# A change to a kernel

A Trainium2 kernel in raw Bass. Each change is traced through the code before it is run; then its result is given, and at the end why.

## The inputs

From the reference program:

~~~python
D_MODEL = 1024
BATCH = 1
SEQ = 256
DEPTH = 1
N_HEADS_A = 8
HEAD_DIM = 64
N_KV_GROUPS = 2
Q_PER_GROUP = N_HEADS_A // N_KV_GROUPS
D_ATTN = N_HEADS_A * HEAD_DIM
D_KV = N_KV_GROUPS * HEAD_DIM
CMP_BLOCK = 32
CMP_STRIDE = 16
CMP_HIDDEN = 256
SLC_BLOCK = 64
N_SELECT = 16
N_LOCAL = 2
WINDOW = 512
Q_CHUNK = 128
ATTN_SCALE = HEAD_DIM ** -0.5
NEG = -1e30
FORCE_SCORE = 1e4
D_RNN = D_MODEL
N_RNN_BLOCKS = 16
RNN_BLOCK = D_RNN // N_RNN_BLOCKS
CONV_WIDTH = 4
LRU_C = 8.0
D_FF = 4 * D_MODEL
EPS = 1e-6
IN_SIZES = (D_ATTN, D_KV, D_KV, D_KV, D_KV, D_KV, D_KV, N_HEADS_A * 3, D_RNN, D_RNN, D_MODEL, D_MODEL)
IN_SPLITS = tuple(int(v) for v in np.cumsum(IN_SIZES)[:-1])
D_IN = int(sum(IN_SIZES))
NA_HEADS = 8
NB_HEADS = 8
NB_KV_HEADS = 2
GRID_W = 64
NA_KH_MAX = 8
NA_KW = 16
WIN = 128
BLOCK = 128
ROPE_THETA = 10000.0
D_FF_2 = 2816
WIDTH_A = NA_HEADS * HEAD_DIM
WIDTH_BQ = NB_HEADS * HEAD_DIM
WIDTH_BKV = NB_KV_HEADS * HEAD_DIM
_drawn_inputs = setup_inputs
def setup_inputs(seed=0):
    out = dict(first_inputs(seed))
    for name, value in second_inputs(seed + 1).items():
        if name != "x":
            out[name + "_2"] = value
    return out
def setup_inputs(seed=0):
    import zlib
    import numpy as np
    out = dict(_drawn_inputs(seed))
    spreads = {}
    factors = {'norm1_w': 6.506,
     'cmp_pos_k': 8.0,
     'cmp_pos_v': 3.28,
     'conv_b': 3.733,
     'lru_b_a': 8.0,
     'lru_b_i': 8.0,
     'norm2_w': 2.992,
     'ffn1_norm_2': 6.591,
     'mix_norm_2': 8.0,
     'na_rpb_2': 6.469,
     'sink_logit_2': 8.0,
     'ffn2_norm_2': 7.382,
     'final_norm_2': 2.737}
    for name, (base, spread) in spreads.items():
        noise = np.random.default_rng([zlib.crc32(name.encode()), seed]).standard_normal(out[name].shape)
        drawn = base * np.exp(spread * noise) if base else spread * noise
        out[name] = __import__('jax').numpy.asarray(drawn.astype(out[name].dtype))
    for name, factor in factors.items():
        out[name] = (out[name] * factor).astype(out[name].dtype)
    return out
~~~

## The kernel

This version passes the check below. Parts that the changes do not touch are left out, as marked.

~~~python
from contextlib import ExitStack
import numpy as np
import concourse.bass as bass
from concourse import mybir
F32 = mybir.dt.float32
F32R = mybir.dt.float32r
ALU = mybir.AluOpType
ACT = mybir.ActivationFunctionType
AX_X = mybir.AxisListType.X
P = 128
T = 256
TT = T // P
D = 1024
KT = D // P
DH = 64
NH = 8
GR = 2
NC = 15
CH = 256
NPOS = 16
# ... lines 21 to 23 left out
QSCALE = -(DH ** -0.5)
# ... lines 25 to 27 left out
Q, KCVC, KSVS, KWVW, CK, CV, XR, GRP, GA, GB = 0, 2, 3, 4, 5, 7, 9, 13, 17, 21
# ... lines 29 to 33 left out
QB, KBVB, GA2, GB2 = QKV2 + 6, QKV2 + 8, QKV2 + 9, QKV2 + 13
# ... lines 35 to 39 left out
C_ID, C_TRIU, C_ZERO, C_CAUS, C_PERM, C_CMP, C_VALID, C_NA, C_COS, C_SIN, C_MHALF = (
    0, 128, 256, 384, 512, 640, 672, 674, 738, 994, 1250)
C_ALL = 1252
# ... lines 43 to 52 left out
    for tt in range(TT):
# ... lines 54 to 68 left out
def build(nc, a, out):
    ctx = ExitStack()
    with ctx:
        def sb(name, shape, dt=F32):
            return ctx.enter_context(nc.sbuf_tensor(name, shape, dt))
        def sem(name):
            return ctx.enter_context(nc.semaphore(name))
        raw = sb("raw", [P, R, PW])
        wh = sb("wh", [P, R, PW], F32R)
        wl = sb("wl", [P, R, PW], F32R)
        acth = sb("acth", [P, KT, T], F32R)
        actl = sb("actl", [P, KT, T], F32R)
        midh = sb("midh", [P, 6, T], F32R)
        midl = sb("midl", [P, 6, T], F32R)
        mrgh = sb("mrgh", [P, KT, T], F32R)
        mrgl = sb("mrgl", [P, KT, T], F32R)
        cst = sb("cst", [P, C_ALL])
        xt = sb("xt", [P, TT, D])
        xs = sb("xs", [P, TT, D])
        vec = sb("vec", [P, V_ALL])
        vrow = sb("vrow", [V_PK, P])
        prow = sb("prow", [V_ALL - V_PK, P])
        gwr = sb("gwr", [P, KT, 24])
        gwh = sb("gwh", [P, KT, 24], F32R)
# ... lines 93 to 98 stand in the diff
        small = sb("small", [P, 64])
        lru = sb("lru", [P, 12, KT])
        nmax = sb("nmax", [P, 3, 4])
        sums = sb("sums", [P, 3, 4])
        coef = sb("coef", [P, 3, 4])
        esink = sb("esink", [P, 3, 2])
        nsink = sb("nsink", [P, NH])
        arena = sb("arena", [P, 15600])
        def carve(at, *shape):
            n = int(np.prod(shape))
            v = arena[:, at:at + n]
            names = "abcd"[:len(shape)]
            if len(shape) == 1:
                return v
            return v.rearrange("p (%s) -> p %s" % (" ".join(names), " ".join(names)),
                               **{k: s for k, s in zip(names, shape)})
        xrp = carve(0, KT, T + CW - 1)
        xc = carve(2080, KT, T)
        igx = carve(4128, KT, T)
        gru = carve(6176, KT, T)
        qT = carve(8224, 4, T)
        ksd = carve(9248, GR, T)
        kwd = carve(9760, GR, T)
# ... lines 122 to 127 stand in the diff
        atok = carve(14368, TT, NH * DH)
        flat = carve(4128, 2, NPOS * 2 * NC)
        abuf = xs[:, :, :].rearrange("p t (k f) -> p (t k) f", f=T)
        gates = sb("gates", [P, TT, NH, 3])
        xsf = xs[:, :, :].rearrange("p t d -> p (t d)")
        vblk = xsf[:, 512:1024].rearrange("p (g r d) -> p g r d", g=GR, r=4)
        pc = xsf[:, 1024:1536].rearrange("p (t h n) -> p t h n", t=TT, h=NH)
        pcT = xsf[:, 1536:2048].rearrange("p (a q) -> p a q", q=P)
        kcd = sb("kcd", [P, GR, NC])
        thr = carve(9760, T)
        nth = carve(9760 + T, T)
        nab = carve(0, TT, NH, T)
        sga2 = carve(4096, KT, T)
        sgb2 = carve(6144, KT, T)
        nabr = carve(4096, TT, NH, T)
        qaT = carve(8192, 4, T)
        kaT = carve(9216, 4, T)
        va = carve(10240, TT, NH * DH)
        qbT = carve(11264, 4, T)
        kbT = carve(12288, T)
        kbd = carve(12544, GR, T)
        vb = carve(13056, TT, P)
        prob2 = carve(13312, TT, T)
# ... lines 151 to 156 stand in the diff
        ffa = xs[:, 0, 0:512]
        ffs = xs[:, 0, 512:1024]
        ps = [ctx.enter_context(nc.psum_tensor(f"ps{i}", [P, 512], F32)) for i in range(2)]
# ... lines 160 to 162 left out
        ident = cst[:, C_ID:C_ID + P]
# ... lines 164 to 181 left out
        act_chain = sem("act_chain")
# ... lines 183 to 201 left out
        kw_evac = sem("kw_evac")
        gw_hi = sem("gw_hi")
        gw_lo = sem("gw_lo")
# ... lines 205 to 211 stand in the diff
        sc_read = sem("sc_read")
        sc_shifted = sem("sc_shifted")
        sc_exped = sem("sc_exped")
# ... lines 215 to 218 left out
        oc_read = sem("oc_read")
# ... lines 220 to 256 left out
        kv_evac = sem("kv_evac")
# ... lines 258 to 287 left out
        def _(sp):
# ... lines 289 to 336 left out
            for tt in range(TT):
                sp.wait_ge(out_ready, tt + 1)
                sp.dma_start(out[0, tt * P:(tt + 1) * P, :], xs[:, tt, :]).then_inc(stored, 16)
            sp.wait_ge(stored, 16 * TT)
        @block.gpsimd
        def _(pool):
            pool.dma_start(cst[:, :], a["consts"]).then_inc(cst_loaded, 16)
# ... lines 344 to 367 left out
            def norm_root(r):
# ... lines 369 to 372 left out
                nc.gpsimd.tensor_scalar(var[:, :], ssq[:, :], 1.0 / D, EPS, ALU.mult, ALU.add).then_inc(pool_chain, 1)
                pool.wait_ge(pool_chain, r + 1)
                nc.gpsimd.tensor_tensor(rstd[:, :], var[:, :], cst[:, C_MHALF:C_MHALF + TT], ALU.pow).then_inc(rstd_ready, 1)
# ... lines 376 to 399 left out
        flath = mrgh[:, :, :].rearrange("p k t -> p (k t)")[:, 0:2 * NPOS * 2 * NC]
        flatl = mrgl[:, :, :].rearrange("p k t -> p (k t)")[:, 0:2 * NPOS * 2 * NC]
# ... lines 402 to 418 left out
        def _(pe):
            def split(n):
                pe.wait_ge(lo_ready, n + 1)
            def three(out_, lh, ll, rh, rl, start, stop, **kw):
                nc.tensor.matmul(out_, lh, rh, start=start, stop=False, **kw)
                nc.tensor.matmul(out_, lh, rl, start=False, stop=False, **kw)
                return nc.tensor.matmul(out_, ll, rh, start=False, stop=stop, **kw)
            def feature_tile(n, kt, c, out_, ah, al):
                h, l = pv(n, kt, wh), pv(n, kt, wl)
                for k in range(kt):
                    last = three(out_, h[:, k, c * P:(c + 1) * P], l[:, k, c * P:(c + 1) * P],
                                 ah[:, k, :], al[:, k, :], k == 0, k == kt - 1)
                return last
            def token_tile(n, c0, c1, tt, out_):
                h, l = pv(n, KT, wh), pv(n, KT, wl)
                s = slice(tt * P, (tt + 1) * P)
                for k in range(KT):
                    last = three(out_, acth[:, k, s], actl[:, k, s], h[:, k, c0:c1], l[:, k, c0:c1],
                                 k == 0, k == KT - 1)
                return last
# ... lines 439 to 448 left out
            def turn_tokens(j):
                for tt in range(TT):
                    pe.wait_ge(xs_ready, TT * j + tt + 1)
                    for k in range(KT):
                        b = ps[(6, 7, 0, 1)[k // 2]]
                        m = nc.tensor.transpose(b[:, (k % 2) * T + tt * P:(k % 2) * T + (tt + 1) * P],
                                                xs[:, tt, k * P:(k + 1) * P], ident)
                        if tt == TT - 1 and k % 2:
                            m.then_inc(xs_turned, 1)
            def seed():
                for b in range(4):
                    nc.tensor.matmul(acc4[:, b, :], cst[:, C_ZERO:C_ZERO + P], cst[:, 0:512], start=True, stop=False)
            pe.wait_ge(cst_loaded, 16)
            pe.wait_ge(vec_loaded, 16 * 12)
            nc.tensor.transpose(ps[2][:, 0:V_PK], vrow[:, :], cst[0:V_PK, C_ID:C_ID + V_PK])
            nc.tensor.transpose(ps[2][:, V_PK:V_ALL], prow[:, :],
                                cst[0:V_ALL - V_PK, C_ID:C_ID + V_ALL - V_PK]).then_inc(vec_turned, 1)
# ... lines 466 to 475 left out
                    m = nc.tensor.matmul(ps[3][:, e * T:(e + 1) * T], q[:, P:T], kd[b:b + DH, g, :], start=True, stop=True)
                m.then_inc(scored, 1)
            def head_turn(k):
# ... lines 479 to 484 stand in the diff
            def head_mix(k):
# ... lines 486 to 491 stand in the diff
                                     start=True, stop=True)
                    for kt in range(TT):
                        c = (2 + 2 * e + kt) * P
                        m = nc.tensor.matmul(ps[6][:, (2 + e) * DH:(3 + e) * DH], probT[:, c:c + P], vsw[:, kt, e, vs],
# ... lines 496 to 504 left out
            def free_bank(n):
                if n in (KCVC, KSVS):
                    pe.wait_ge(q_evac, n - 1)
                elif n == KWVW:
                    pe.wait_ge(flat_ready, 2)
                elif n == XR:
                    pe.wait_ge(ks_evac, 1)
                elif n == XR + 1:
                    pe.wait_ge(kw_evac, 1)
                elif XR + 2 <= n < UPA:
                    group = (n - 2 - XR) // 4
                    pe.wait_ge((xr_evac, gr_evac, ga_evac, gb_evac)[group], (n - 2 - XR) % 4 + 1)
# ... lines 517 to 558 stand in the diff
                                         start=c == 0, stop=c == 1)
                    for g in range(GR):
                        for c in range(2):
                            m = nc.tensor.matmul(ps[7][0:NC, 192 + DH * g:192 + DH * (g + 1)],
# ... lines 563 to 570 stand in the diff
                    b = DH * e
                    for tt in range(TT):
                        for t in range(4):
                            m = nc.tensor.matmul(ps[7][:, (tt * 4 + t) * NC:(tt * 4 + t + 1) * NC],
# ... lines 575 to 589 stand in the diff
                    for g in range(GR):
                        m = nc.tensor.matmul(ps[7][:, g * T:(g + 1) * T], pcT[:, tt * 2 + g, :],
                                             vblk[:, g, :, :].rearrange("p r d -> p (r d)"), start=True, stop=True)
                    m.then_inc(oc_done, 1)
                if XR + 4 <= n < XR + 4 + KT:
                    t = n - XR - 4
# ... lines 596 to 605 left out
                if n == GA + 1:
                    pe.wait_ge(normed, NH)
                    pe.wait_ge(oc_read, 2)
                    for k in range(4):
                        for tt in range(TT):
                            m = nc.tensor.transpose(ps[4 + k // 2][:, (k % 2) * T + tt * P:(k % 2) * T + (tt + 1) * P],
                                                    atok[:, tt, k * P:(k + 1) * P], ident)
# ... lines 613 to 700 left out
            def turn2_(k):
                pe.wait_ge(exped, NH + k + 1)
                pe.wait_ge(probT_ready, NH + k)
                for i in range(4):
                    tt, kt = i // 2, i % 2
                    m = nc.tensor.transpose(ps[3][:, i * P:(i + 1) * P], prob2[:, tt, kt * P:(kt + 1) * P], ident)
                m.then_inc(turned, 1)
            def mix2(k):
                pe.wait_ge(probT_ready, NH + k + 1)
                pe.wait_ge(normed, NH + k)
                if k == 0:
# ... lines 712 to 719 stand in the diff
                        c = (2 * tt + kt) * P
                        m = nc.tensor.matmul(ps[4][:, tt * DH:(tt + 1) * DH], probT2[:, c:c + P], vt[kt],
                                             start=kt == 0, stop=kt == 1)
# ... lines 723 to 733 left out
            def free_bank2(n):
                last = {QKV2 + 2: (qa_evac, 1), QKV2 + 3: (ka_evac, 1), QKV2 + 4: (va_evac, 1),
                        QKV2 + 5: (qa_evac, 2), QB: (ka_evac, 2), QB + 1: (va_evac, 2),
                        KBVB: (qb_evac, 1), GA2: (qb_evac, 2), GA2 + 1: (kv_evac, 1)}
                if n in last:
                    pe.wait_ge(*last[n])
                elif n >= GA2 + 2:
                    u = n - GA2 - 2
                    pe.wait_ge((ga_evac, gb_evac)[u // 4], 4 + u % 4 + 1)
            def turn_out(tok):
                for k in range(4):
                    for tt in range(TT):
                        m = nc.tensor.transpose(ps[5 + k // 2][:, (k % 2) * T + tt * P:(k % 2) * T + (tt + 1) * P],
                                                tok[:, tt, k * P:(k + 1) * P], ident)
                m.then_inc(atok_turned, 1)
            for n in range(QKV2, BRA):
                split(n)
                free_bank2(n)
                o = ps[n % 2]
# ... lines 753 to 761 stand in the diff
                        m.then_inc(panel_done, 1)
                    heads2(n, c)
                if n in (QB + 1, KBVB):
# ... lines 765 to 768 left out
                    nc.tensor.matmul(ps[7][:, :], cst[:, C_PERM:C_PERM + P],
                                     qbT[:, 2 * u:2 * u + 2, :].rearrange("p a t -> p (a t)"),
                                     start=True, stop=True).then_inc(rope_done, 1)
# ... lines 772 to 777 stand in the diff
                    pe.wait_ge(normed, 2 * NH)
                    turn_out(atok2)
                if n == GB2 + 3:
# ... lines 781 to 783 left out
            for br, (n0, ah, al) in enumerate(((BRA, midh, midl), (BRB, acth, actl))):
                pe.wait_ge(midl_ready, 2 + br)
                for u in range(2):
                    split(n0 + u)
                    for c in range(4):
                        if c % 2 == 0:
                            if br == 0 and u == 0:
                                pe.wait_ge(gb_evac, 8)
                            elif br == 0:
                                pe.wait_ge(upa_evac, 4 + c // 2 + 1)
                            elif u == 0:
# ... lines 795 to 797 left out
                        m = feature_tile(n0 + u, 4, c, ps[c // 2][:, (c % 2) * T:(c % 2 + 1) * T], ah, al)
# ... lines 799 to 802 left out
        def _(act):
            ac = [0]
            def link(ins):
                ac[0] += 1
                ins.then_inc(act_chain, 1)
                act.wait_ge(act_chain, ac[0])
            def hi(n):
# ... lines 810 to 812 left out
                nc.scalar.activation(wh[:, n % R, :], raw[:, n % R, :], ACT.Copy).then_inc(hi_ready, 1)
            def hi_in_loop(i, n):
                if n < END:
                    act.wait_ge(panel_loaded[n % R], i * 32 + 16 * (n // R + 1))
                    act.wait_ge(panel_done, i * 6 + (n - R + 1))
                    nc.scalar.activation(wh[:, n % R, :], raw[:, n % R, :], ACT.Copy).then_inc(hi_ready, 1)
            def square_sum(r):
# ... lines 820 to 823 left out
                nc.scalar.activation(xs[:, 0, :], xt[:, 0, :], ACT.Square, accum_out=ssq[:, 0:1]).then_inc(ssq_ready, 1)
            def norm_hi(j, v):
                if j == 0:
                    act.wait_ge(vec_ready, 1)
                for k in range(KT):
                    act.wait_ge(xs_turned, 4 * j + k // 2 + 1)
                    nc.scalar.activation(acth[:, k, :], ps[(6, 7, 0, 1)[k // 2]][:, (k % 2) * T:(k % 2 + 1) * T],
                                         ACT.Copy, scale=vcol(v, k)).then_inc(acth_ready, 1)
# ... lines 832 to 835 left out
            nc.scalar.activation(lru[:, 1, :], lru[:, 0, :], ACT.Exp, scale=-1.0).then_inc(exp_lam, 1)
            norm_hi(0, V_N1)
            act.wait_ge(small_loaded, 64)
            nc.scalar.activation(gwh[:, :, :], gwr[:, :, :], ACT.Copy).then_inc(gw_hi, 1)
            def done(n):
                act.wait_ge(panel_done, n + 1)
            def keys_values(b, kd, e, ev):
# ... lines 843 to 850 stand in the diff
                for i, (c0, c1) in enumerate(((0, P), (P, 2 * P), (2 * P, 4 * P), (4 * P, 6 * P))):
                    m = nc.scalar.activation(prob[:, c0:c1], prob[:, c0:c1], ACT.Exp, scale=-1.0,
                                             bias=nmax[:, o, i:i + 1], accum_out=sums[:, o, i:i + 1])
                m.then_inc(exped, 1)
            def head_copy(k):
# ... lines 856 to 858 left out
                nc.scalar.activation(probT[:, :], acc4[:, 2:4, :].rearrange("p b c -> p (b c)")[:, 0:768],
                                     ACT.Copy).then_inc(probT_ready, 1)
            for n in range(ML):
                hi(n + 2)
                if n in (Q + 1, Q + 2):
                    u = n - Q - 1
                    done(n - 1)
                    nc.scalar.activation(qT[:, 2 * u:2 * u + 2, :].rearrange("p a t -> p (a t)"), ps[u][:, :], ACT.Copy,
                                         scale=QSCALE).then_inc(q_evac, 1)
                if n == KCVC + 1:
                    act.wait_ge(flat_ready, 2)
                    nc.scalar.activation(flath, flat[:, :, :].rearrange("p s c -> p (s c)"), ACT.Copy).then_inc(flath_ready, 1)
                if n == KSVS + 1:
                    done(KSVS)
                    keys_values(ps[KSVS % 2], ksd, 0, ks_evac)
                if n == KWVW + 1:
# ... lines 875 to 882 stand in the diff
                if 0 <= k < NH:
# ... lines 884 to 900 stand in the diff
                    u = n - GRP - 1
                    done(n - 1)
                    nc.scalar.activation(gru[:, 2 * u:2 * u + 2, :].rearrange("p a t -> p (a t)"), ps[(n - 1) % 2][:, :],
                                         ACT.Copy).then_inc(gr_evac, 1)
                for g0, sg, ev in ((GA, sga, ga_evac), (GB, sgb, gb_evac)):
                    if g0 < n <= g0 + 4:
# ... lines 907 to 910 left out
                        nc.scalar.activation(sg[:, 2 * u:2 * u + 2, :].rearrange("p a t -> p (a t)"), ps[(n - 1) % 2][:, :],
                                             ACT.Tanh, scale=0.5).then_inc(ev, 1)
                if n == GRP + 5:
                    act.wait_ge(gr_evac, 4)
                    nc.scalar.activation(gru[:, :, :], gru[:, :, :], ACT.Gelu_apprx_tanh).then_inc(gr_gelu, 1)
                t = n - XR - 5
                if 0 <= t < KT:
# ... lines 918 to 921 left out
                    nc.scalar.activation(igx[:, t, :], b[:, T:2 * T], ACT.Tanh, scale=0.5, bias=lru[:, 9, t:t + 1])
# ... lines 923 to 935 left out
                if n == GA + 2:
                    act.wait_ge(atok_turned, 1)
                    nc.scalar.activation(midh[:, 0:4, :].rearrange("p k t -> p (k t)"),
                                         acc4[:, 2:4, :].rearrange("p b c -> p (b c)"), ACT.Copy).then_inc(midh_ready, 1)
                if n == UPA:
                    done(UPA - 1)
                    for hf in range(2):
                        act.wait_ge(rnn_ready, hf + 1)
                        nc.scalar.activation(acth[:, 4 * hf:4 * hf + 4, :], gru[:, 4 * hf:4 * hf + 4, :],
                                             ACT.Copy).then_inc(rnnh_ready, 1)
                if UPR < n <= UPR + 4:
                    u = n - UPR - 1
                    act.wait_ge(mrg_sum, u + 1)
                    nc.scalar.activation(mrgh[:, 2 * u:2 * u + 2, :], sga[:, 2 * u:2 * u + 2, :], ACT.Copy,
                                         scale=0.5).then_inc(mrgh_ready, 1)
# ... lines 951 to 997 left out
            def copy2(k):
                act.wait_ge(turned, NH + k + 1)
                act.wait_ge(mixed, NH + k)
                nc.scalar.activation(probT2[:, :], ps[3][:, :], ACT.Copy).then_inc(probT_ready, 1)
            def exp2(k):
# ... lines 1003 to 1009 left out
                for tt in range(TT):
                    m = nc.scalar.activation(prob2[:, tt, :], prob2[:, tt, :], ACT.Exp, scale=-1.0,
# ... lines 1012 to 1021 left out
            for n in range(QKV2, F2):
                hi(n + 2)
                b = ps[(n - 1) % 2][:, :]
                if n - 1 in (QKV2, QKV2 + 3, QB, QB + 1):
                    done(n - 1)
                    dst, ev, u = ((qaT, qa_evac, (n - 1 - QKV2) // 3) if n - 1 < QB else (qbT, qb_evac, n - 1 - QB))
                    nc.scalar.activation(dst[:, 2 * u:2 * u + 2, :].rearrange("p a t -> p (a t)"), b, ACT.Copy,
                                         scale=QSCALE).then_inc(ev, 1)
                if n - 1 in (QKV2 + 2, QKV2 + 5):
                    u = (n - 1 - QKV2) // 3
                    done(n - 1)
                    nc.scalar.activation(va[:, :, 256 * u:256 * (u + 1)], b.rearrange("p (t c) -> p t c", t=TT),
                                         ACT.Copy).then_inc(va_evac, 1)
# ... lines 1035 to 1042 stand in the diff
                    if g0 < n <= g0 + 4:
                        u = n - g0 - 1
                        done(n - 1)
                        if g0 == GA2 and u == 0:
                            act.wait_ge(nab_ready, 2)
                        nc.scalar.activation(sg[:, 2 * u:2 * u + 2, :].rearrange("p a t -> p (a t)"), b,
                                             ACT.Tanh, scale=0.5).then_inc(ev, 1)
                if n in (GA2 + 4, GB2 + 4):
# ... lines 1051 to 1054 left out
                    dst = acth if br else midh
                    nc.scalar.activation(dst[:, 0:2, :].rearrange("p k t -> p (k t)"), ps[5][:, :], ACT.Copy)
                    nc.scalar.activation(dst[:, 2:4, :].rearrange("p k t -> p (k t)"), ps[6][:, :],
                                         ACT.Copy).then_inc(midh_ready, 1)
                if n in (BRB + 1, BRB + 2):
                    for u in range(2 * (n - BRB - 1), 2 * (n - BRB)):
                        act.wait_ge(mrg_sum, 4 + u + 1)
                        nc.scalar.activation(mrgh[:, 2 * u:2 * u + 2, :], sga2[:, 2 * u:2 * u + 2, :], ACT.Copy,
                                             scale=0.5).then_inc(mrgh_ready, 1)
# ... lines 1064 to 1068 left out
        def _(dve):
            dc = [0]
            def link(ins):
                dc[0] += 1
                ins.then_inc(dve_chain, 1)
                dve.wait_ge(dve_chain, dc[0])
# ... lines 1075 to 1082 left out
            def square_sum(r):
# ... lines 1084 to 1087 left out
                nc.vector.tensor_tensor_reduce(out=xs[:, 1, :], in0=xt[:, 1, :], in1=xt[:, 1, :], scale=1.0, scalar=0.0,
                                               op0=ALU.mult, op1=ALU.add, accum_out=ssq[:, 1:2]).then_inc(ssq_ready_d, 1)
                dve.wait_ge(rstd_ready, r + 1)
            def normalise():
                for tt in range(TT):
                    nc.vector.tensor_scalar(xs[:, tt, :], xt[:, tt, :], rstd[:, tt:tt + 1], None, ALU.mult).then_inc(xs_ready, 1)
# ... lines 1094 to 1112 left out
            nc.vector.tensor_tensor(gwl[:, :, :], gwr[:, :, :], gwh[:, :, :].bitcast(F32), ALU.subtract).then_inc(gw_lo, 1)
# ... lines 1114 to 1144 left out
            def head_norm(k):
# ... lines 1146 to 1150 left out
                for e in range(2):
                    for tt in range(TT):
                        i = 2 * tt + e
                        at = atok[:, tt, DH * k:DH * (k + 1)]
# ... lines 1155 to 1181 left out
            def gate_a(sg, u, bank):
                s = sg[:, 2 * u:2 * u + 2, :].rearrange("p a t -> p (a t)")
                nc.vector.scalar_tensor_tensor(s, s, 1.0, bank, ALU.add, ALU.mult).then_inc(upa_evac, 1)
            def gate_b(sa, sg, u, bank, e):
                dst = sa[:, 2 * u:2 * u + 2, :].rearrange("p a t -> p (a t)")
                s = sg[:, 2 * u:2 * u + 2, :].rearrange("p a t -> p (a t)")
                nc.vector.scalar_tensor_tensor(s, s, 1.0, bank, ALU.add, ALU.mult).then_inc(upr_evac, 1)
                dve.wait_ge(upr_evac, 4 * e + u + 1)
                nc.vector.tensor_tensor(dst, dst, s, ALU.add).then_inc(mrg_sum, 1)
# ... lines 1191 to 1195 left out
            for n in range(ML):
                if n == KCVC + 1:
                    done(KCVC)
                    for s in range(2):
                        for l in range(2):
                            for g in range(GR):
                                first = ps[KCVC % 2][DH * g:DH * (g + 1), s * T + l:s * T + l + 1]
                                win = bass.AP(first.tensor, first.offset, [first.ap[0], [2, NPOS], [16, NC]])
                                dst = flat[DH * l:DH * (l + 1), s, :].rearrange("p (j g n) -> p j g n", g=GR, n=NC)[:, :, g, :]
                                pos = vec[DH * l:DH * (l + 1), V_PK + NPOS * s:V_PK + NPOS * (s + 1)]
                                m = nc.vector.tensor_tensor(dst, win, pos.unsqueeze(2).broadcast_to([DH, NPOS, NC]), ALU.add)
                        m.then_inc(flat_ready, 1)
                k = n - CK - 1
# ... lines 1209 to 1213 left out
                if n == KCVC + 1:
                    dve.wait_ge(flath_ready, 1)
                    nc.vector.tensor_tensor(flatl, flat[:, :, :].rearrange("p s c -> p (s c)"), flath.bitcast(F32),
                                            ALU.subtract).then_inc(flatl_ready, 1)
# ... lines 1218 to 1231 stand in the diff
                                              ps[7][0:DH, 128:128 + 2 * NC])
                    for r in range(4):
# ... lines 1234 to 1241 stand in the diff
                                            cm.unsqueeze(2).broadcast_to([P, TT, 4, NC]), ALU.add).then_inc(sc_read, 1)
# ... lines 1243 to 1253 stand in the diff
                    link(nc.vector.tensor_reduce(small[:, 24:40], pcv, AX_X, ALU.add))
                    link(nc.vector.reciprocal(c16, small[:, 24:40]))
                    link(nc.vector.tensor_tensor(cth, cth, gates[:, :, :, 0], ALU.mult))
# ... lines 1257 to 1264 stand in the diff
                t = n - XR - 3
                if 0 <= t < KT:
                    conv(t)
                t = n - XR - 5
                if 0 <= t < KT:
                    dve.wait_ge(lru_act, t + 1)
                    q2 = xrp[:, t, 0:T]
                    link(nc.vector.tensor_tensor(q2, abuf[:, t, :], abuf[:, t, :], ALU.mult))
                    nc.vector.scalar_tensor_tensor(q2, q2, 1.0, nth[:, :], ALU.add, ALU.mult).then_inc(lru_q, 1)
# ... lines 1274 to 1281 left out
                if n == UPA:
                    for hf in range(2):
                        ts = slice(4 * hf, 4 * hf + 4)
                        dve.wait_ge(rnnh_ready, hf + 1)
                        nc.vector.tensor_tensor(actl[:, ts, :], gru[:, ts, :], acth[:, ts, :].bitcast(F32),
# ... lines 1287 to 1298 left out
            def residual(last):
                done(last)
                for tt in range(TT):
                    nc.vector.tensor_tensor(xt[:, tt, :], xt[:, tt, :],
                                            acc4[:, 2 * tt:2 * tt + 2, :].rearrange("p b c -> p (b c)"),
                                            ALU.add).then_inc(x_summed, 1)
# ... lines 1305 to 1407 left out
            def rope(x, swapped, r1, r2, width, done_count):
                dve.wait_ge(rope_done, done_count)
                reps = width // T
                def table(c):
                    return cst[:, c:c + T].unsqueeze(1).broadcast_to([P, reps, T])
# ... lines 1413 to 1416 left out
                return nc.vector.tensor_tensor(x, r1, r2, ALU.add)
            for n in range(QKV2, F2):
# ... lines 1419 to 1425 left out
                if n in (QB + 2, QB + 3):
                    u = n - QB - 2
                    rope(qbT[:, 2 * u:2 * u + 2, :].rearrange("p a t -> p (a t)"), ps[7][:, :], rope1, rope2, 2 * T,
# ... lines 1429 to 1434 stand in the diff
                    m.then_inc(kb_ready, 1)
                heads2(n, 0)
                if n in (GA2 + 4, GB2 + 4):
                    br = n == GB2 + 4
                    dve.wait_ge(midh_ready, 2 + br)
                    dl, dh = (actl, acth) if br else (midl, midh)
# ... lines 1441 to 1484 left out
~~~

## The check

Each version is built for the chip and then run in the instruction-level simulator with its race detector on. The run must end, and the outputs must be finite and agree with the reference within bounds. A version can fail by a data race, a semaphore race, a deadlock, NaN or inf, wrong values, a read of memory that it has not written, or a refusal by the build. The simulator fills memory that was never written with NaN and refuses most reads of bytes that still belong to an earlier tile.

## Change 1, to the kernel above

~~~diff
--- before.py
+++ after.py
@@ -93,6 +93,8 @@
         gwl = sb("gwl", [P, KT, 24], F32R)
         cw2 = sb("cw2", [P, 2, 2, DH])
         hid = sb("hid", [P, 2, 2, 2 * NC])
+        hidt = sb("hidt", [2 * NC, 2 * CH])
+        gatT = sb("gatT", [24, T])
         ssq = sb("ssq", [P, TT])
         var = sb("var", [P, TT])
         rstd = sb("rstd", [P, TT])
@@ -122,6 +124,7 @@
         vsw = carve(10272, TT, 2, P)
         prob = carve(10784, 768)
         probT = carve(11552, 768)
+        vT = carve(10784, 2, T)
         sga = carve(10272, KT, T)
         bd = carve(12320, KT, 2, P)
         sgb = carve(12320, KT, T)
@@ -151,6 +154,7 @@
         probT2 = carve(13824, 512)
         atok2 = carve(14336, TT, NH * DH)
         btok = xs[:, 0, :].rearrange("p (t n) -> p t n", t=TT)
+        vbT = xs[:, 0, 0:T]
         rope1 = xs[:, 1, 0:512]
         rope2 = xs[:, 1, 512:1024]
         fnb = carve(0, D)
@@ -205,7 +209,12 @@
         gates_done = sem("gates_done")
         gates_tanh = sem("gates_tanh")
         gates_ready = sem("gates_ready")
+        hidt_ready = sem("hidt_ready")
+        hid_turned = sem("hid_turned")
         hid_ready = sem("hid_ready")
+        gates_turned = sem("gates_turned")
+        v_turned = sem("v_turned")
+        v_ready = sem("v_ready")
         ckv_done = sem("ckv_done")
         ckv_ready = sem("ckv_ready")
         sc_done = sem("sc_done")
@@ -479,6 +488,8 @@
                 pe.wait_ge(exped, k + 1)
                 if k:
                     pe.wait_ge(probT_ready, k)
+                else:
+                    pe.wait_ge(gates_ready, 1)
                 for i in range(6):
                     m = nc.tensor.transpose(ps[4 + i // 4][:, (i % 4) * P:(i % 4 + 1) * P], prob[:, i * P:(i + 1) * P], ident)
                 m.then_inc(turned, 1)
@@ -486,6 +497,8 @@
                 pe.wait_ge(probT_ready, k + 1)
                 if k:
                     pe.wait_ge(normed, k)
+                else:
+                    pe.wait_ge(v_ready, 1)
                 vs = slice(DH * (k // 4), DH * (k // 4) + DH)
                 for e in range(2):
                     nc.tensor.matmul(ps[6][:, e * DH:(e + 1) * DH], probT[:, e * P:(e + 1) * P], vsw[:, 0, e, vs],
@@ -517,42 +530,48 @@
             for n in range(UPA):
                 split(n)
                 free_bank(n)
-                if n in (KSVS, KWVW):
-                    feature_tile(n, KT, 0, ps[n % 2][:, 0:T], acth, actl)
-                    for tt in range(TT):
-                        m = token_tile(n, P, 2 * P, tt, ps[n % 2][:, T + tt * P:T + (tt + 1) * P])
-                elif CK <= n < XR:
+                if CK <= n < XR:
                     s, u = (n - CK) // 2, (n - CK) % 2
                     if n == CK:
                         pe.wait_ge(flatl_ready, 1)
                     h, l = pv(n, KT, wh), pv(n, KT, wl)
-                    for c in range(2):
-                        for k in range(KT):
-                            at = (s * NPOS + u * KT + k) * 2 * NC
-                            m = three(ps[7][:, (2 * s + c) * 2 * NC:(2 * s + c + 1) * 2 * NC],
-                                      h[:, k, c * P:(c + 1) * P], l[:, k, c * P:(c + 1) * P],
-                                      flath[:, at:at + 2 * NC], flatl[:, at:at + 2 * NC],
-                                      n == CK and c == 0 and k == 0, u == 1 and k == KT - 1, skip_group_check=True)
+                    for k in range(KT):
+                        at = (s * NPOS + u * KT + k) * 2 * NC
+                        m = three(ps[7][0:2 * NC, s * CH:(s + 1) * CH], flath[:, at:at + 2 * NC], flatl[:, at:at + 2 * NC],
+                                  h[:, k, :], l[:, k, :], u == 0 and k == 0, u == 1 and k == KT - 1)
                 else:
                     for c in range(2):
                         m = feature_tile(n, KT, c, ps[n % 2][:, c * T:(c + 1) * T], acth, actl)
                 m.then_inc(panel_done, 1)
                 if n == KWVW:
                     pe.wait_ge(gw_lo, 1)
-                    for tt in range(TT):
-                        s = slice(tt * P, (tt + 1) * P)
-                        for k in range(KT):
-                            m = three(ps[5][:, tt * 24:(tt + 1) * 24], acth[:, k, s], actl[:, k, s],
-                                      gwh[:, k, :], gwl[:, k, :], k == 0, k == KT - 1)
+                    for k in range(KT):
+                        m = three(ps[5][0:24, 0:T], gwh[:, k, :], gwl[:, k, :], acth[:, k, :], actl[:, k, :],
+                                  k == 0, k == KT - 1)
                     m.then_inc(gates_done, 1)
                 if n == CK:
                     pe.wait_ge(q_evac, 2)
                     pe.wait_ge(ks_evac, 1)
                     pe.wait_ge(kw_evac, 1)
+                    for e in range(2):
+                        for tt in range(TT):
+                            m = nc.tensor.transpose(ps[6][:, (2 * tt + e) * P:(2 * tt + e + 1) * P],
+                                                    vT[:, e, tt * P:(tt + 1) * P], ident)
+                    m.then_inc(v_turned, 1)
                     pe.wait_ge(gates_tanh, 1)
+                    for tt in range(TT):
+                        m = nc.tensor.transpose(ps[5][:, tt * 24:(tt + 1) * 24], gatT[:, tt * P:(tt + 1) * P],
+                                                cst[0:24, C_ID:C_ID + 24])
+                    m.then_inc(gates_turned, 1)
                 if CK <= n < CK + NH + 2:
                     heads(n - CK)
                 if n == XR:
+                    pe.wait_ge(hidt_ready, 1)
+                    for i in range(4):
+                        m = nc.tensor.transpose(ps[7][:, i * 2 * NC:(i + 1) * 2 * NC], hidt[:, i * P:(i + 1) * P],
+                                                cst[0:2 * NC, C_ID:C_ID + 2 * NC])
+                    m.then_inc(hid_turned, 1)
+                if n == XR + 1:
                     pe.wait_ge(hid_ready, 1)
                     for c in range(2):
                         nc.tensor.matmul(ps[7][0:DH, 128:128 + 2 * NC], cw2[:, 0, c, :], hid[:, 0, c, :],
@@ -563,8 +582,8 @@
                                                  hid[:, 1, c, NC * g:NC * (g + 1)], cw2[:, 1, c, :],
                                                  start=c == 0, stop=c == 1)
                     m.then_inc(ckv_done, 1)
-                if n in (XR + 1, XR + 2):
-                    e = n - XR - 1
+                if n in (XR + 2, XR + 3):
+                    e = n - XR - 2
                     pe.wait_ge(ckv_ready, 1)
                     if e:
                         pe.wait_ge(sc_read, 1)
@@ -575,15 +594,15 @@
                                                  qT[b:b + DH, t, tt * P:(tt + 1) * P], kcd[b:b + DH, t // 2, :],
                                                  start=True, stop=True)
                     m.then_inc(sc_done, 1)
-                if n == XR + 4:
+                if n == XR + 5:
                     pe.wait_ge(pc_ready, 1)
                     for i in range(2 * TT):
                         tt, g = i // 2, i % 2
                         m = nc.tensor.transpose(ps[7][:, i * P:(i + 1) * P],
                                                 pc[:, tt, 4 * g:4 * g + 4, :].rearrange("p h n -> p (h n)"), ident)
                     m.then_inc(pc_turned, 1)
-                if n in (XR + 5, XR + 6):
-                    tt = n - XR - 5
+                if n in (XR + 6, XR + 7):
+                    tt = n - XR - 6
                     pe.wait_ge(pcT_ready, 1)
                     if tt:
                         pe.wait_ge(oc_read, 1)
@@ -712,8 +731,6 @@
                     pe.wait_ge(va_evac, 1)
                 if k == 4:
                     pe.wait_ge(va_evac, 2)
-                if k == NH:
-                    pe.wait_ge(kv_evac, 1)
                 vt = head2(k)[2]
                 for tt in range(TT):
                     for kt in range(TT):
@@ -753,9 +770,6 @@
                 for c in range(2):
                     if n in (QKV2 + 2, QKV2 + 5):
                         m = token_tile(n, 0, 256, c, o[:, c * T:(c + 1) * T])
-                    elif n == KBVB and c == 1:
-                        for tt in range(TT):
-                            m = token_tile(n, P, 2 * P, tt, o[:, T + tt * P:T + (tt + 1) * P])
                     else:
                         m = feature_tile(n, KT, c, o[:, c * T:(c + 1) * T], acth, actl)
                     if c == 1:
@@ -772,6 +786,8 @@
                 if n == GA2:
                     pe.wait_ge(kv_evac, 1)
                     pe.wait_ge(rope_read, 2)
+                    for tt in range(TT):
+                        nc.tensor.transpose(ps[7][:, T + tt * P:T + (tt + 1) * P], vbT[:, tt * P:(tt + 1) * P], ident)
                     nc.tensor.matmul(ps[7][:, 0:T], cst[:, C_PERM:C_PERM + P], kbT[:, :],
                                      start=True, stop=True).then_inc(rope_done, 1)
                 if n == GA2 + 3:
@@ -843,8 +859,7 @@
                 for g in range(GR):
                     for half in range(2):
                         nc.scalar.activation(kd[DH * half:DH * (half + 1), g, :], b[DH * g:DH * (g + 1), 0:T], ACT.Copy)
-                nc.scalar.activation(vsw[:, :, e, :], b[:, T:2 * T].rearrange("p (t c) -> p t c", c=P),
-                                     ACT.Copy).then_inc(ev, 1)
+                nc.scalar.activation(vT[:, e, :], b[:, T:2 * T], ACT.Copy).then_inc(ev, 1)
             def head_exp(k):
                 act.wait_ge(masked, k + 1)
                 o = k % 3
@@ -875,8 +890,11 @@
                     done(KWVW)
                     keys_values(ps[KWVW % 2], kwd, 1, kw_evac)
                     act.wait_ge(gates_done, 1)
-                    nc.scalar.activation(gates[:, :, :, :].rearrange("p t h b -> p (t h b)"), ps[5][:, 0:48],
-                                         ACT.Tanh, scale=0.5).then_inc(gates_tanh, 1)
+                    nc.scalar.activation(gatT[:, :], ps[5][0:24, 0:T], ACT.Tanh, scale=0.5).then_inc(gates_tanh, 1)
+                if n == CK + 1:
+                    act.wait_ge(v_turned, 1)
+                    nc.scalar.activation(vsw[:, :, :, :].rearrange("p t e c -> p (t e c)"), ps[6][:, :],
+                                         ACT.Copy).then_inc(v_ready, 1)
                 k = n - CK - 1
                 if 0 <= k - 1 < NH:
                     head_copy(k - 1)
@@ -884,17 +902,16 @@
                     head_exp(k)
                 if n == XR:
                     done(XR - 1)
-                    nc.scalar.activation(hid[:, :, :, :].rearrange("p s c n -> p (s c n)"), ps[7][:, 0:8 * NC],
-                                         ACT.Gelu_apprx_tanh).then_inc(hid_ready, 1)
+                    nc.scalar.activation(hidt[:, :], ps[7][0:2 * NC, :], ACT.Gelu_apprx_tanh).then_inc(hidt_ready, 1)
                 if XR < n <= XR + 4:
                     u = n - XR - 1
                     done(n - 1)
                     nc.scalar.activation(xrp[:, 2 * u:2 * u + 2, CW - 1:CW - 1 + T],
                                          ps[(n - 1) % 2][:, :].rearrange("p (a t) -> p a t", a=2), ACT.Copy).then_inc(xr_evac, 1)
-                if n == XR + 4:
+                if n == XR + 5:
                     act.wait_ge(sc_shifted, 1)
                     nc.scalar.activation(pc[:, :, :, 0:NC], pc[:, :, :, 0:NC], ACT.Exp, scale=-1.0).then_inc(sc_exped, 1)
-                if n == XR + 5:
+                if n == XR + 6:
                     act.wait_ge(pc_turned, 1)
                     nc.scalar.activation(pcT[:, :, :].rearrange("p a q -> p (a q)"), ps[7][:, :], ACT.Copy).then_inc(pcT_ready, 1)
                 if GRP < n <= GRP + 4:
@@ -1035,8 +1052,7 @@
                 if n - 1 == KBVB:
                     done(n - 1)
                     nc.scalar.activation(kbT[:, :], b[:, 0:T], ACT.Copy)
-                    nc.scalar.activation(vb[:, :, :], b[:, T:2 * T].rearrange("p (t c) -> p t c", c=P),
-                                         ACT.Copy).then_inc(kv_evac, 1)
+                    nc.scalar.activation(vbT[:, :], b[:, T:2 * T], ACT.Copy).then_inc(kv_evac, 1)
                 heads2(n - 1, 1)
                 heads2(n, 0)
                 for g0, sg, ev in ((GA2, sga2, ga_evac), (GB2, sgb2, gb_evac)):
@@ -1218,14 +1234,19 @@
                 if n == KWVW:
                     link(nc.vector.memset(pc[:, :, :, :], 0.0))
                     link(nc.vector.memset(vblk[:, :, :, :], 0.0))
-                if n == KWVW + 1:
-                    dve.wait_ge(gates_tanh, 1)
-                    gf = gates[:, :, :, :].rearrange("p t h b -> p (t h b)")
-                    link(nc.vector.tensor_scalar(gf, gf, 0.5, 0.5, ALU.mult, ALU.add))
+                if n == CK + 1:
+                    dve.wait_ge(gates_turned, 1)
+                    nc.vector.tensor_scalar(gates[:, :, :, :].rearrange("p t h b -> p (t h b)"), ps[5][:, 0:48], 0.5, 0.5,
+                                            ALU.mult, ALU.add).then_inc(gates_ready, 1)
+                    dve.wait_ge(gates_ready, 1)
                     dve.wait_ge(padded, 1)
                 if 0 <= k - 2 < NH:
                     head_norm(k - 2)
                 if n == XR + 1:
+                    dve.wait_ge(hid_turned, 1)
+                    nc.vector.tensor_copy(hid[:, :, :, :].rearrange("p s c n -> p (s c n)"),
+                                          ps[7][:, 0:8 * NC]).then_inc(hid_ready, 1)
+                if n == XR + 2:
                     dve.wait_ge(ckv_done, 1)
                     for half in range(2):
                         nc.vector.tensor_copy(kcd[DH * half:DH * (half + 1), :, :].rearrange("p g n -> p (g n)"),
@@ -1234,8 +1255,8 @@
                         m = nc.vector.tensor_copy(vblk[GS * r:GS * r + NC, :, r, :],
                                                   ps[7][0:NC, 192:192 + 2 * DH].rearrange("p (g d) -> p g d", g=GR))
                     m.then_inc(ckv_ready, 1)
-                if n in (XR + 2, XR + 3):
-                    e = n - XR - 2
+                if n in (XR + 3, XR + 4):
+                    e = n - XR - 3
                     dve.wait_ge(sc_done, e + 1)
                     cm = cst[:, C_CMP:C_CMP + TT * NC].rearrange("p (t n) -> p t n", n=NC)
                     nc.vector.tensor_tensor(pc[:, :, e::2, 0:NC], ps[7][:, 0:8 * NC].rearrange("p (t h n) -> p t h n", t=TT, h=4),
@@ -1243,11 +1264,11 @@
                 pcv = pc[:, :, :, :].rearrange("p t h n -> p (t h) n")[:, :, 0:NC]
                 def over_n(v):
                     return v.unsqueeze(2).broadcast_to([P, TT * NH, NC])
-                if n == XR + 3:
+                if n == XR + 4:
                     dve.wait_ge(sc_read, 2)
                     link(nc.vector.tensor_reduce(small[:, 8:24], pcv, AX_X, ALU.min))
                     nc.vector.tensor_tensor(pcv, pcv, over_n(small[:, 8:24]), ALU.subtract).then_inc(sc_shifted, 1)
-                if n == XR + 4:
+                if n == XR + 5:
                     dve.wait_ge(sc_exped, 1)
                     c16 = small[:, 40:56]
                     cth = c16.rearrange("p (t h) -> p t h", t=TT)
@@ -1257,8 +1278,8 @@
                     link(nc.vector.tensor_tensor(cth, cth, cst[:, C_VALID:C_VALID + TT].unsqueeze(2).broadcast_to([P, TT, NH]),
                                                  ALU.mult))
                     nc.vector.tensor_tensor(pcv, pcv, over_n(c16), ALU.mult).then_inc(pc_ready, 1)
-                if n in (XR + 6, XR + 7):
-                    tt = n - XR - 6
+                if n in (XR + 7, XR + 8):
+                    tt = n - XR - 7
                     dve.wait_ge(oc_done, tt + 1)
                     nc.vector.tensor_tensor(atok[:, tt, :], atok[:, tt, :], ps[7][:, :], ALU.add).then_inc(oc_read, 1)
                     dve.wait_ge(oc_read, tt + 1)
@@ -1429,6 +1450,7 @@
                          u + 1).then_inc(qb_ready, 1)
                 if n == GA2 + 1:
                     link(rope(kbT[:, :], ps[7][:, 0:T], rope1[:, 0:T], rope2[:, 0:T], T, 3))
+                    nc.vector.tensor_copy(vb[:, :, :].rearrange("p t c -> p (t c)"), ps[7][:, T:2 * T])
                     for g in range(GR):
                         for half in range(2):
                             m = nc.vector.tensor_copy(kbd[DH * half:DH * (half + 1), g, :], kbT[DH * g:DH * (g + 1), :])
~~~

### Trace

1. Hunks in order.
- New SBUF `hidt` [30,512] and `gatT` [24,256].
- `vT` at arena 10784, over `prob`.
- `vbT` over xs[:,0,0:256].
- Semaphores `hidt_ready`, `hid_turned`, `gates_turned`, `v_turned`, `v_ready`.
- `head_turn(0)` waits `gates_ready`; `head_mix(0)` waits `v_ready`.
- Panel loop: V panels become feature tiles, CK..CV panels give ps[7][0:30,:], gates give ps[5][0:24,0:T]; transposes are added into ps[6], ps[5], ps[7].
- The compressed branch moves one panel later on PE, ACT and DVE.
- `mix2` drops its `kv_evac` wait; KBVB's V is transposed in ps[7] at GA2.
- ACT: `vT`, `gatT`, `vsw`, `hidt`, `vbT`. DVE: gates affine, `hid` copy, `vb` copy.

2. Space. Growth is 2048 + 1024 = 3072 bytes a partition. `i * 32` against `i * 6` panels gives R = 3; with PW = 2048, raw/wh/wl take 73728. Adding acth/actl 16384, mid 12288, mrg 16384, cst 5008, xt/xs 16384, vrow/prow 1024, gw 2304, cw2 1024, hid 480, the small tiles 864, arena 62400, gates 192 and kcd 120 gives 208584. `vec` is at most 1024, since vrow and prow have at most 128 rows each. Total at most 212680, under about 208 KiB. PW is on a left-out line, but the 8x256 panels fit 2048. It fits, narrowly.

3. Does `vT` collide with `prob`? `vT` is 10784..11296, inside `prob`; `vsw` ends at 10784. ACT writes vT[:,0] at n=4 and vT[:,1] at n=5. PE at CK waits `ks_evac` and `kw_evac`, transposes, then runs heads(0), whose score increments `scored`. `head_exp(0)` waits `masked`; the mask's body is left out, but it consumes that score. Matmuls complete in program order, so the transposes have finished reading.

4. Layout: the transpose of vT[:, e, tt] lands at (2*tt+e)*P, and `vsw` flattens as "t e c": equal. ps[6] is read by ACT at CK+1 and rewritten by head_mix(0) only after `pe.wait_ge(v_ready, 1)`.

5. Gates. The output [24,256] comes from a 24-column stationary operand. ACT reads ps[5] and increments `gates_tanh`; PE waits it before transposing into ps[5][:,0:48]. DVE waits `gates_turned`, reads, and increments `gates_ready`; head_turn(0), which writes ps[4] and ps[5], waits that. 0.5*tanh+0.5 commutes with a transpose. `padded` is now awaited one iteration later; its writer is left out.

6. Compression. s=0 writes columns 0:256 over two panels, s=1 writes 256:512. The Trainium skill's PSUM page says first_mm clears bits over the whole bank but no data; the s=0 group has finished when s=1 starts, so its sum stays. ACT at XR waits `done(XR - 1)` and reads all 30x512. Transpose i=2s+c goes to columns 30i, which matches "s c n". DVE copies to `hid`, and PE at XR+1 waits `hid_ready` before writing ps[7].

7. Deadlock in the shifted chain? PE XR waits ACT XR, which needs panel 8. PE XR+1 waits DVE XR+1, which needs PE XR. PE XR+2 waits `ckv_ready` from DVE XR+2, which needs PE XR+1. At XR+5, DVE waits `sc_exped` from ACT XR+5, which needs DVE XR+4; PE XR+5 then gets `pc_ready`. PE XR+6 waits ACT's `pcT_ready` at XR+6, which needs PE XR+5. PE XR+7 waits `oc_read` 1 from DVE XR+7, which needs `oc_done` 1 of PE XR+6. Each wait points backward; no cycle in the printed lines.

8. Does the one-panel shift outlive a buffer? `abuf` is all of xs cut in eights: abuf[:,t] = xsf[256t:256t+256]. `vblk` is xsf[512:1024], so vblk g=0 is abuf[2] and g=1 is abuf[3]. `pc` is abuf[4:6], `pcT` abuf[6:8]. DVE waits `lru_act` t+1 at n = XR+5+t and squares abuf[:,t], so abuf[:,2] must be written no later than that step; the printed ACT block for t=2 is at XR+7.

9. Last vblk reader. Before: PE at XR+5 and XR+6, with the block preceding the gate block `if XR + 4 <= n < XR + 4 + KT`. The t=2 gate is issued at XR+6, after the tt=1 vblk matmul, so a wait on that gate result covered both vblk readers. Now: PE at XR+6 (tt=0) and XR+7 (tt=1). The t=2 gate still issues at XR+6, before the tt=1 reader.

10. What else could hold ACT at XR+7? n=16: `hi(18)` waits at most `panel_done` 16, met by panel 15. The gru block waits `done(15)`. Both precede PE's tt=1 vblk matmuls. The t=2 gate result also precedes them. PE at XR+7 must do panel 16, then wait `oc_read` 1 (DVE's add after `oc_done` 1), and only then read vblk[:,0] and vblk[:,1]. ACT meanwhile can write abuf[:,2] over vblk[:,0]. No printed line orders the two. Lines 918-921 and 923-935 are left out, and an `oc_done` wait there would close it; none is printed. Under the likely timing the write could even land first and spoil `oc` for tt=1.

11. abuf[:,4] falls at XR+9, after pc's last reads at XR+5; abuf[:,6] at XR+11, after pcT's last read at XR+7, covered by gates t=4 and t=6 issued later on PE. GA+1 (XR+9) waits `oc_read` 2 from DVE XR+8: fine.

12. Second layer. ACT writes vbT after done(KBVB); PE at GA2 waits `kv_evac`. The transposes fill ps[7][:,256:512], and the rope matmul in 0:256 clears only bits, while its `rope_done` follows the transposes. DVE copies to `vb` before the kbd copies that increment `kb_ready`. btok shares xs[:,0], but those heads need kbd first. The removed `kv_evac` wait in mix2 is replaced through `kb_ready`, whose PE wait is left out; the DVE queue is in order.

13. Weighing. The staging transposes, layouts, bank handovers and the wait graph hold. The fault met first is the PE read of `vblk` for tt=1 at XR+7 against the ACT write of abuf[:,2] at XR+7: the former protection was the order of the oc block before the t=2 gate, and the shift removes it. The forecast is a data race in SBUF, with the left-out ACT lines as the remaining doubt.

Verdict before the run: it fails with a data race (chance of passing: 32 in 100).

### Result

The version failed with a data race.

~~~text
RaceCondition: Single-core race (core 0)
READ(xs) without proper synchronization with prior op WRITE(xs) which is Activation instruction #106, but this READ is only synchronized with Activation instructions through #102.
Prior Instruction I-5176 : ACT Activation wait:S[act_chain]>=3 out=[dt.float32@xs_set+512:[[2048, 128], [1, 256]]] in=[dt.float32@arena_set+9760:[[15600, 128], [1, 256]], dt.float32@lru_set+50:[[96, 128], [1, 1]], dt.float32@lru_set+50:[[96, 128], [1, 1]], 0] func=ActivationFunctionType.Exp 
Current Instruction I-1470 :  PE Matmult wait:S[oc_read]>=1 out=[dt.float32@ps7_set:[[512, 128], [1, 256]]] in=[dt.float32@xs_set+512:[[2048, 128], [1, 256]], dt.float32@xs_set+1792:[[2048, 128], [1, 128]]] start_tensor_calc=True stop_tensor_calc=True tile_size=(128, 128) tile_position=(0, 0) 
~~~

## Trying a fix

Step 10 found this. The Activation write at `xs_set+512` is `abuf[:, 2]`, over `vblk[:, 0]`; `lru_set+50` confirms t=2. In the PE read, `xs_set+1792` is `pcT[:, 2, :]`, hence tt=1. ACT must wait for the second `oc_done` before that `Exp`.

~~~diff
--- before.py
+++ after.py
@@ -931,4 +931,6 @@
                     act.wait_ge(gr_evac, 4)
                     nc.scalar.activation(gru[:, :, :], gru[:, :, :], ACT.Gelu_apprx_tanh).then_inc(gr_gelu, 1)
+                if n == XR + 7:
+                    act.wait_ge(oc_done, 2)
                 t = n - XR - 5
                 if 0 <= t < KT:
~~~

Both `vblk` readers now finish before ACT enters its t=2 block; later `abuf` writes follow, so `pc` and `pcT` are covered too. PE reaches the second increment through `gr_evac` 2 and `oc_read` 1, both available before this ACT wait completes, so no printed cycle appears. No space is added. The remaining risks are left-out gate waits and a second fault in the later `vbT` path, whose printed ordering holds. A pass is likely. Chance of passing: 84 in 100.

The patched version passed the check.

The pass confirms that the wait for `oc_done` 2 closes the reported race, and no later fault showed in the simulator; the patched version was not run on a chip. The patch cures the fault and keeps the whole change. It gives up an overlap: ACT's t = 2 block, its `igx` line included, no longer runs beside the tt = 1 matmuls. The pass does not prove each hunk alone.

## Why change 1 failed

The architecture page of the Trainium skill gives the rule: engines run independently unless a semaphore orders them. Before change 1 the tt = 1 read stood ahead of the t = 2 gate in PE's iteration XR+6, so that gate's result covered it. The change moved the read and left the gates at `t = n - XR - 4`. A chip could read the Exp output as `vblk` (not run).

The trace in hindsight. The verdict before the run was right. Steps 8 to 10 decided it, and they hold. Step 10 left open an `oc_done` wait in the unprinted ACT lines; the message settles that nothing ordered the pair, and its "prior op WRITE" confirms that the overwrite was recorded ahead of the read. Step 2 rested on an unseen PW, step 3 on the unprinted mask, step 5 on the unseen writer of `padded`, steps 9 and 11 on ACT's unprinted wait for the gate results, step 12 on an unseen PE wait. The patched version's pass shows no fault there in the simulator.

To carry over. When a stage moves to a later iteration, list each buffer it reads that shares bytes with another view, and check that the overwriting engine still waits for the last moved read itself or for something ordered after that read has completed.
